# A change to a kernel

A Trainium2 kernel in raw Bass. Each change is traced through the code before it is run; then its result is given, and at the end why.

## The inputs

From the reference program:

~~~python
D_MODEL = 1024
BATCH = 1
SEQ = 512
DEPTH = 2
N_MIXERS = 2
HEAD_DIM_A = 64
DIL_GROUPS = ((128, 1), (512, 4), (2048, 16))
HEADS_PER_GROUP_A = 6
N_HEADS_A = HEADS_PER_GROUP_A * len(DIL_GROUPS)
WIDTH_A = N_HEADS_A * HEAD_DIM_A
N_BUCKETS = 32
T5_MAX_DISTANCE = 1024
N_HEADS_B = 16
QK_NOPE_DIM = 64
QK_ROPE_DIM = 32
V_HEAD_DIM = 64
Q_LORA_RANK = 256
KV_LORA_RANK = 128
WIDTH_B = N_HEADS_B * V_HEAD_DIM
IN_B = Q_LORA_RANK + KV_LORA_RANK + QK_ROPE_DIM + WIDTH_B
ROPE_THETA = 10000.0
Q_BLOCK = 128
DEPTH_A = (DEPTH + N_MIXERS - 1) // N_MIXERS
DEPTH_B = DEPTH // N_MIXERS
DEEPNORM_ALPHA = (2.0 * DEPTH) ** 0.25
DEEPNORM_BETA = (8.0 * DEPTH) ** -0.25
LN_EPS = 1e-5
RMS_EPS = 1e-6
NEG_INF = -1e30
N_META = 16
D_RNN = D_MODEL
LRU_HEADS = 16
LRU_HEAD_DIM = D_RNN // LRU_HEADS
CONV_A = 4
LRU_C = 8.0
D_CONV = D_MODEL
CONV_B = 3
N_GROUPS = 4
EXPERTS_PER_GROUP = 8
N_EXPERTS = N_GROUPS * EXPERTS_PER_GROUP
TOP_K = 2
D_EXPERT = D_MODEL // 2
BLK = 128
def setup_inputs(seed=0):
    out = dict(first_inputs(seed))
    for name, value in second_inputs(seed + 1).items():
        if name != "x":
            out[name + "_2"] = value
    return out
def setup_inputs(seed=0):
    import zlib
    import numpy as np
    out = dict(_drawn_inputs(seed))
    spreads = {}
    factors = {'c': 2.848,
     'rel_bias': 8.0,
     'ada_b': 8.0,
     'a_w_in': 4.845,
     'a_w_out': 6.33,
     'b_w_in': 2.958,
     'b_q_norm': 8.0,
     'b_w_uq': 8.0,
     'b_kv_norm': 8.0,
     'b_w_out': 2.967,
     'lru_conv_b_2': 3.353,
     'lru_b_a_2': 41.419,
     'lru_b_i_2': 21.352,
     'moe_b_group_2': 5.532,
     'moe_b_expert_2': 17.858}
    for name, (base, spread) in spreads.items():
        noise = np.random.default_rng([zlib.crc32(name.encode()), seed]).standard_normal(out[name].shape)
        drawn = base * np.exp(spread * noise) if base else spread * noise
        out[name] = __import__('jax').numpy.asarray(drawn.astype(out[name].dtype))
    for name, factor in factors.items():
        out[name] = (out[name] * factor).astype(out[name].dtype)
    return out
~~~

## The kernel

This version passes the check below. Parts that the changes do not touch are left out, as marked.

~~~python
from contextlib import ExitStack
import numpy as np
import concourse.bass as bass
from concourse import mybir
F32 = mybir.dt.float32
BF16 = mybir.dt.bfloat16
I32 = mybir.dt.int32
U32 = mybir.dt.uint32
ALU = mybir.AluOpType
ACT = mybir.ActivationFunctionType
AX = mybir.AxisListType
P = 128
D = 1024
DC = D // P
S = 512
NT = S // P
META = 16
TM = META + S
GROUPS = 3
HPG = 6
HD = 64
WA = GROUPS * HPG * HD
GW = HPG * HD
GC = GW // P
# ... lines 25 to 28 left out
HB = 16
# ... lines 30 to 53 left out
def constants():
# ... lines 55 to 64 left out
    heads = np.zeros((HPG, GC, P), np.float32)
    for c in range(GC):
        for f in range(P):
            heads[2 * c + f // HD, c, f] = 1.0
# ... lines 69 to 93 left out
TURN = {k: n for n, k in enumerate(STREAM)}
PROWS = {}
_at = 0
for _n, _k in (("c", 8), ("ada_b", 48), ("qn", 2), ("kvn", 1), ("conv_w", 32), ("conv_b", 8), ("b_a", 8),
               ("b_i", 8), ("lam", 8)):
    PROWS[_n] = _at
    _at += _k
NROWS = _at
SC0 = P
def with_router(out, l, order):
    j = []
    for i, t in enumerate(order):
        j += [f"{out}_{t}"] + ([f"router{l}_{order[i - 2]}"] if i > 1 else [])
    return j + [f"router{l}_{t}" for t in order[-2:]] + [f"ranks{l}", f"table{l}"]
def plan_jobs():
    j = ["params", "taps", "mod0_0"] + [f"toep{g}" for g in range(3)] + [f"mod0_{s}" for s in range(1, 4)]
    j += [f"qkv0_{i}" for i in range(10)]
    for u in range(36):
        j += FILL_A.get(u, [])
    j += ["negmax2", "den2", "sgA_7", "sgA_8"]
# ... lines 114 to 123 stand in the diff
        j += [f"uy_{c}", f"ux_{c}"] + ([f"ra_{c - 1}", f"ri_{c - 1}"] if c else [])
    j += ["ra_7", "ri_7"]
    j += with_router("outC", 0, (4, 0, 1, 2, 3))
    for c in range(DC):
        j += [f"cg_{c}", f"cv_{c}", f"bg_{c}"]
    j += with_router("outD", 1, (0, 1, 2, 3))
    return j
FILL_A = {}
for _i in range(10):
    FILL_A.setdefault(2 + 2 * _i, []).append(f"qkv1_{_i}")
    FILL_A.setdefault(26 + _i * 4 // 10, []).append(f"qkv2_{_i}")
for _i, (_l, _s) in enumerate(LATE_MODS):
    FILL_A.setdefault(MOD_AT[_i], []).append(f"mod{_l}_{_s}")
FILL_A[25] = ["gateb0"]
for _i in range(7):
    FILL_A.setdefault(32 + _i * 4 // 7, []).append(f"sgA_{_i}")
for _g in range(2):
    FILL_A[33 + _g] += [f"negmax{_g}", f"den{_g}"]
# ... lines 142 to 150 stand in the diff
            return ctx.enter_context(nc.sbuf_tensor(name, shape, dt))
        def sem(name):
            return ctx.enter_context(nc.semaphore(name))
        ring = sb("ring", [P, SLABS * SLAB])
        arena = sb("arena", [P, 24576])
        lnp = sb("lnp", [P, 2, D])
        gate_b = sb("gate_b", [P, D])
        ident = sb("ident", [P, P])
        ones = sb("ones", [P, P])
        before = sb("before", [P, P], BF16)
        ones_h = sb("ones_h", [P, P], BF16)
        cols = sb("cols", [P, SC0 + 24])
        csilu = sb("csilu", [P, 2, DC])
        mod = sb("mod", [P, 2, 24])
        lamc = sb("lamc", [P, 4, DC])
        half_b = sb("half_b", [P, 2, DC])
        spec = sb("spec", [P, 64])
        expert_of = arena[:, 24528:24560]
        group_of = sb("group_of", [P, NE])
        negm = sb("negm", [P, GROUPS, NT, HPG])
        den = sb("den", [P, GROUPS, NT, HPG])
        nmax = sb("nmax", [P, 8])
        dsum = sb("dsum", [P, 8])
        slot_ids = arena[:, 24448:24488].bitcast(I32)
        slot_tok = arena[:, 24488:24528].bitcast(I32)
        load_i = mod[0:1].rearrange("p l n -> p (l n)")[:, 0:NE].bitcast(I32)
        over_i = sb("over_i", [1, 16], I32)
        gates = sb("gates", [P, 2, 5])
        ps = ctx.enter_context(nc.psum_tensor("ps", [P, 8, 512], F32))
        def at(o, n):
            return arena[:, o:o + n]
        X = at(0, 5 * D).rearrange("p (t d) -> p t d", d=D)
        HT = at(5120, DC * TM).rearrange("p (c t) -> p c t", t=TM)
        R0 = 9344
        qkv_at = [0, R0 + 4608]
        oT_a = at(R0, 9 * S).rearrange("p (c t) -> p c t", t=S)
# ... lines 187 to 193 stand in the diff
        v_g = [at(qkv_at[g % 2] + 3072, NT * GW).rearrange("p (t f) -> p t f", f=GW) for g in range(GROUPS)]
        sg_a = at(qkv_at[1], 9 * S).rearrange("p (c t) -> p c t", t=S)
        rows_m = at(R0 + 9216, 3 * S).rearrange("p (g t) -> p g t", t=S)
        rows_d = at(R0 + 10752, 3 * S).rearrange("p (g t) -> p g t", t=S)
        rows_t = at(R0 + 12288, S)
        rows_s = at(R0 + 12800, S)
        vB = at(0, NT * D).rearrange("p (t f) -> p t f", f=D)
        sgB = at(R0, DC * S).rearrange("p (c t) -> p c t", t=S)
        qB = [at(R0 + 4096 + 512 * i, S) for i in range(4)]
        kB = [at(R0 + 8192 + 512 * i, S) for i in range(4)]
        q_swap = at(R0 + 10240, S)
        krB = at(R0 + 6144, S)
# ... lines 206 to 212 stand in the diff
        gx = at(R0 + 5280, 2 * TM).rearrange("p (c t) -> p c t", t=TM)
        root = at(R0 + 6336, 2 * TM).rearrange("p (c t) -> p c t", t=TM)
        wa_bd = at(R0 + 7392, 4 * P).rearrange("p (t i f) -> p t i f", t=2, i=2)
        upad = at(R0 + 12672, TM + 3)
        tA = at(R0 + 13204, TM)
        tB = at(R0 + 13732, TM)
        xcs = [at(R0 + 8192 + TM * i, TM) for i in range(2)]
        NC_ = S + 2
        zT = at(R0, DC * S).rearrange("p (c t) -> p c t", t=S)
        zpad = [at(R0 + 4224 + 528 * i, NC_) for i in range(2)]
        cgs = [at(R0 + 5280 + 528 * i, NC_) for i in range(2)]
        xe = [at(R0 + D * i, D) for i in range(2)]
        xeT = [at(R0 + 2048 + D * i, D).rearrange("p (c t) -> p c t", t=P) for i in range(2)]
        zg = [at(R0 + 4096 + 512 * i, 512) for i in range(2)]
        hb = [at(R0 + 5120 + 512 * i, 512).rearrange("p (c t) -> p c t", t=P) for i in range(2)]
        yo = [at(R0 + 6144 + D * i, D) for i in range(2)]
        yin = [at(R0 + 2 * D * i, 2 * D).rearrange("p (k d) -> p k d", k=2) for i in range(5)]
        rw = at(R0 + 12288, 2 * DC * 36).rearrange("p (l c n) -> p l c n", l=2, c=DC)
        rb = at(R0 + 12864, 72).rearrange("p (l n) -> p l n", l=2)
        lg = at(R0 + 12936, 5 * 40).rearrange("p (t n) -> p t n", n=40)
# ... lines 233 to 260 left out
        hsel = lnp[0:HPG, 0, 0:GC * P].rearrange("p (c f) -> p c f", f=P)
# ... lines 262 to 264 left out
        bvec = dram("bias_vectors", [HPG, 3, 512])
        x1_d = dram("x1_rows", [S, D])
        h_d = [dram(f"h_rows{l}", [(TM, S)[l], D]) for l in range(2)]
        ya_d = [dram(f"assignment_rows{l}", [2 * (TM, S)[l], D]) for l in range(2)]
# ... lines 269 to 282 left out
        scores_ready, scores_read = sem("scores_ready"), sem("scores_read")
        max_ready, probs_ready = sem("max_ready"), sem("probs_ready")
        pt_ready, pt_copied, pv_done, o_copied = (sem(n) for n in ("pt_ready", "pt_copied", "pv_done", "o_copied"))
# ... lines 286 to 315 left out
        def tokens(tile):
            return slice(0, META) if tile == 4 else slice(META + P * tile, META + P * (tile + 1))
# ... lines 318 to 329 left out
        def turn_bank(n, h):
            return ps[:, 4 + 2 * (n % 2) + h, :]
# ... lines 332 to 353 left out
        def consumed(turn):
# ... lines 355 to 358 left out
            last = {
# ... lines 360 to 370 left out
            return proj_done, JOB[last] + 1
        def source(kind, l, s):
# ... lines 373 to 395 left out
            if kind == "sc_in":
                return cols_(a["sc_w_in_2"][0], D * s[0] + 512 * s[1], 512)
# ... lines 398 to 404 left out
        def expert_slab(turn, w):
            return shaped(turn, DC, FE) if w < 2 else shaped(turn, FC, D)
# ... lines 407 to 409 left out
        def _(sp):
# ... lines 411 to 415 left out
            def experts(l):
                base = TURN[("expert", l, (0, 0))]
                for pair in (0, None):
                    if pair == 0:
# ... lines 420 to 455 left out
        def _(pe):
            count = [0]
            def begin(name, ahead=0):
# ... lines 459 to 462 left out
                return ps[:, 2 * (n % 2), :], ps[:, 2 * (n % 2) + 1, :]
# ... lines 464 to 466 left out
            def product(dst, pairs):
                for i, (w, m) in enumerate(pairs):
                    ins = pe.matmul(dst, w, m, start=i == 0, stop=i == len(pairs) - 1)
                return ins
# ... lines 471 to 500 left out
            def router(l):
                def tile(t):
# ... lines 503 to 507 left out
                    end(product(b0[0:rows_of(t), 0:36], [(HT[:, k, tokens(t)], rw[:, l, k, :]) for k in range(DC)]))
# ... lines 509 to 511 left out
            def chunk(banks, w, cols_, moving, m, lo, hi):
                for b, (s0, s1) in [(banks[0], moving)] if isinstance(moving[0], int) else zip(banks, moving):
                    c0, c1 = max(s0, lo), min(s1, hi)
                    if c0 < c1:
                        ins = product(b[0:m, c0 - s0:c1 - s0], [(w[:, k, cols_], HT[:, k, c0:c1]) for k in range(DC)])
# ... lines 517 to 551 left out
            def gate_rows(l):
                pe.wait_ge(diag_ready, l + 1)
                b0, b1 = begin(f"gateb{l}")
                product(b0, [(ones[:], gate_b[:, 0:512])])
                end(product(b1, [(ones[:], gate_b[:, 512:1024])]))
# ... lines 557 to 565 left out
            for g in range(3):
                b0, _ = begin(f"toep{g}")
                end(product(b0[0:HPG, :], [(relb[0:NB + 1, HPG * g:HPG * (g + 1)], bsel[0:NB + 1, g, :])]))
# ... lines 569 to 573 left out
            def qkv(g, i):
# ... lines 575 to 580 left out
                if t < 2:
                    c = i - 3 * t
                    feature_major(f"qkv{g}_{i}", w, slice(P * c, P * (c + 1)), WHOLE)
                else:
# ... lines 585 to 588 left out
                    end(product(b0[:, 0:GW], [(lhs[k], w[:, k, :]) for k in range(DC)]))
            def sg_a_job(c):
                turn = TURN[("win_a", 0, (3, c // 3))]
                landed(pe, turn)
                feature_major(f"sgA_{c}", shaped(turn, DC, GW), slice(P * (c % 3), P * (c % 3 + 1)), WHOLE)
            def rows_job(name):
# ... lines 595 to 597 left out
                for n in range(NT):
                    ins = pe.transpose(b0[0:HPG, P * n:P * (n + 1)], (negm if name[0] == "n" else den)[:, g, n, :], ident[:])
                end(ins)
            def scores_a(u):
                g, h, n = UNITS_A[u]
# ... lines 603 to 607 left out
                b = ps[:, 4 + u % 2, :]
                lo, c = 64 * (h % 2), h // 2
                q, k = q_g[g][lo:lo + 64, c, :], k_g[g][lo:lo + 64, c, :]
                if g == 0:
                    k0, k1 = max(0, n - 1), min(NT, n + 2)
                    ins = pe.matmul(b[:, 0:P * (k1 - k0)], q[:, P * n:P * (n + 1)], k[:, P * k0:P * k1], start=True, stop=True)
                else:
                    for n in range(NT):
                        t = slice(P * n, P * (n + 1))
                        ins = pe.matmul(b[:, t], q[:, t], k[:, t], start=True, stop=True)
                ins.then_inc(scores_ready, 1)
            def width_a(u):
                g, _, n = UNITS_A[u]
                return 512 if g else P * (min(NT, n + 2) - max(0, n - 1))
            def turn_probs(u, sp, width):
                pe.wait_ge(probs_ready, u + 1)
                if u >= 2:
                    pe.wait_ge(pt_copied, u - 1)
                b = ps[:, (6, 1)[u % 2], :]
                for i in range(width // P):
                    ins = pe.transpose(b[:, P * i:P * (i + 1)], sp[u % 3][:, P * i:P * (i + 1)], ident[:])
# ... lines 629 to 650 stand in the diff
                if u < NUA:
                    scores_a(u)
                for name in FILL_A.get(u, []):
                    if name[:3] == "qkv":
                        qkv(int(name[3]), int(name[5:]))
                    elif name[:3] == "mod":
                        modulation(int(name[3]), int(name[5:]))
                    elif name == "gateb0":
                        gate_rows(0)
                    elif name[:-1] in ("negmax", "den"):
                        rows_job(name)
                    else:
# ... lines 663 to 670 stand in the diff
            sg_a_job(8)
            pe.wait_ge(factors_ready, 1)
            for c in range(9):
                b0, _ = begin(f"fac_{c}")
                end(product(b0, [(hsel[:, c % 3, :], rows_m[0:HPG, c // 3, :])]))
            turns = [TURN[("wout_a", 0, s)] for s in range(3)]
            for t in turns:
                landed(pe, t)
            parts = [(shaped(turns[k // 4], 4 if k < 8 else 1, D), k % 4) for k in range(9)]
            taken(pe, "fac_7")
            taken(pe, "fac_8")
            pe.wait_ge(pt_copied, NUA)
            pe.wait_ge(o_copied, 9)
            t0 = TURN[("win_b", 0, 0)]
            w = shaped(t0, DC, 416)
            out_and_turn(1, 0, range(NT), lambda t: token_major(f"outA_{t}", t, lambda k: oT_a[:, k, P * t:P * (t + 1)], parts),
                         early=[(f"lat_{c}", t0, w, slice(P * c, P * (c + 1)), WHOLE) for c in range(2)])
            ht_wait(pe, 1)
            for c in range(4):
                feature_major(f"lat_{c}", w, slice(P * c, P * c + (P if c < 3 else ROPE)), WHOLE, m=P if c < 3 else ROPE)
            pe.wait_ge(lat_sq, 3)
            b0, _ = begin("rms0")
            end(product(b0, [(ones[:], sgB[:, 0, :]), (ones[:], sgB[:, 1, :])]))
            b0, _ = begin("rms1")
            end(product(b0, [(ones[:], sgB[:, 2, :])]))
            gate_rows(1)
            def sg_b_job(c):
                turn = TURN[("win_b", 0, 1 + c // 4)]
                landed(pe, turn)
                feature_major(f"sgB_{c}", shaped(turn, DC, 512), slice(P * (c % 4), P * (c % 4 + 1)), WHOLE)
            for c in range(2):
                sg_b_job(c)
            tkv, tq_ = TURN[("ukv", 0, 0)], TURN[("uq", 0, 0)]
            landed(pe, tkv)
            landed(pe, tq_)
            wkv = slab(tkv)[:, 0:2048]
            wv = wkv.rearrange("p (h x f) -> p h x f", h=HB, x=2)
            wq = shaped(tq_, 2, HB * QW)
            pe.wait_ge(lat_ready, 3)
            for t in range(NT):
                b0, b1 = begin(f"vB_{t}")
                for h, b in enumerate((b0, b1)):
                    ins = pe.matmul(b, latB[:, 2, P * t:P * (t + 1)], wv[:, 8 * h:8 * h + 8, 1, :], start=True, stop=True)
                end(ins)
            def qn_kn(h):
                b0, _ = begin(f"qn_{h}")
# ... lines 717 to 728 stand in the diff
                        pe.wait_ge(kr_ready, 5)
                        taken(pe, "vB_2")
                        taken(pe, "vB_3")
                    pe.wait_ge(qr_ready, h + 1)
                    taken(pe, f"kn_{h}")
                pe.wait_ge(scores_read, U - 1)
                b = ps[:, 4 + U % 2, :]
# ... lines 736 to 761 stand in the diff
            for t in turns:
                landed(pe, t)
            parts_b = [(shaped(turns[k // 4], 4, D), k % 4) for k in range(DC)]
            start_out("outB_0", 0, 0, lambda k: oT_b[:, k, 0:P], parts_b)
            pe.wait_ge(o_copied, 17)
            pe.wait_ge(meta_in, 16)
            turn_tile(2, 4)
            out_and_turn(2, 1, range(NT), lambda t: token_major(f"outB_{t}", t, lambda k: oT_b[:, k, P * t:P * (t + 1)],
                                                                [(shaped(turns[k // 4], 4, D), k % 4) for k in range(DC)]),
                         early=[(f"{n}_0", t, shaped(t, DC, 512), slice(0, P), BOTH)
                                for n, t in (("uy", TURN[("lru_in", 0, 0)]), ("ux", TURN[("lru_in", 0, 2)]))])
            ht_wait(pe, 2)
            def lru_gates(c):
                pe.wait_ge(bd_in[c % 2], 16 * 4 * (c // 2 + 1))
                pe.wait_ge(xc_ready, c + 1)
                for i, name in enumerate(("ra", "ri")):
                    b0, b1 = begin(f"{name}_{c}")
                    for h, b in enumerate((b0, b1)):
                        ins = pe.matmul(b[:, 0:264], wa_bd[:, c % 2, i, :], xcs[c % 2][:, 264 * h:264 * h + 264], start=True, stop=True)
                    end(ins)
            for c in range(DC):
                for s, name in ((c // 4, "uy"), (2 + c // 4, "ux")):
                    turn = TURN[("lru_in", 0, s)]
                    landed(pe, turn)
                    feature_major(f"{name}_{c}", shaped(turn, DC, 512), slice(P * (c % 4), P * (c % 4 + 1)), BOTH)
# ... lines 787 to 793 left out
            parts_c = [(shaped(turns[k // 4], 4, D), k % 4) for k in range(DC)]
# ... lines 795 to 797 left out
            out_and_turn(3, 2, (4, 0, 1, 2, 3), lambda t: token_major(f"outC_{t}", t, lambda k: yT[:, k, tokens(t)],
                                                                      [(shaped(turns[k // 4], 4, D), k % 4) for k in range(DC)]),
                         router(0), hold=True)
            def route(l):
# ... lines 802 to 804 left out
                for t in tiles:
                    product(b0[:, NE * t:NE * (t + 1)], [(before[:], ohb[:, t, :])] + [(ones_h[:], ohb[:, s, :]) for s in range(t)])
                end(product(b0[:, 160:192], [(ones_h[:], ohb[:, s, :]) for s in tiles]))
# ... lines 808 to 814 left out
            def turn_slots(E, par):
                pe.wait_ge(xe_landed[par], (E - par) * 8 + 16)
                pe.wait_ge(xet_copied, E)
                for c in range(DC):
                    ins = pe.transpose(ps[:, c // 4, P * (c % 4):P * (c % 4 + 1)], xe[par][:, P * c:P * (c + 1)], ident[:])
                ins.then_inc(xe_used, 1)
            def up_down(w, src, dst):
                for f in range(FC):
                    ins = product(dst[:, P * f:P * (f + 1)], [(w[:, k, P * f:P * (f + 1)], src[:, k, :]) for k in range(DC)])
                return ins
            def down(w, par):
                for h in range(2):
                    ins = product(ps[:, 6 + h, :], [(hb[par][:, k, :], w[:, k, 512 * h:512 * h + 512]) for k in range(FC)])
                return ins
            def expert(l, e, par, base, with_next=True):
# ... lines 830 to 837 left out
                g, u = ps[:, 2 + 2 * par, :], ps[:, 3 + 2 * par, :]
# ... lines 839 to 846 left out
                for k in range(FC):
                    if k % 2 == 0:
                        pe.wait_ge(hb_ready, E * 2 + 1 + k // 2)
                    for h in range(2):
                        ins = pe.matmul(ps[:, 6 + h, :], hb[par][:, k, :], w[:, k, 512 * h:512 * h + 512], start=k == 0, stop=k == FC - 1)
                ins.then_inc(y_ready, 1)
            def over_blocks(l):
# ... lines 854 to 856 left out
                for j in range(NOVER):
                    with pe.If(n_over > j):
                        pe.wait_ge(o["x"], 16 * (j + 1))
                        for c in range(DC):
                            ins = pe.transpose(ps[:, c // 4, P * (c % 4):P * (c % 4 + 1)], xe[0][:, P * c:P * (c + 1)], ident[:])
# ... lines 862 to 864 left out
                        up_down(expert_slab(base, 0), xeT[0], ps[:, 2, :]).then_inc(o["g"], 1)
                        up_down(expert_slab(base + 1, 1), xeT[0], ps[:, 3, :]).then_inc(o["g"], 1)
# ... lines 867 to 890 left out
            start_early([(f"{n}_0", t, shaped(t, DC, 512), slice(0, P), HALVES)
# ... lines 892 to 894 left out
            for c in range(DC):
                for t, name in ((1, "cg"), (2, "cv"), (0, "bg")):
                    turn = TURN[("sc_in", 0, (t, c // 4))]
                    landed(pe, turn)
                    feature_major(f"{name}_{c}", shaped(turn, DC, 512), slice(P * (c % 4), P * (c % 4 + 1)),
# ... lines 900 to 905 left out
            out_and_turn(5, 4, range(NT), lambda t: token_major(f"outD_{t}", t, lambda k: zT[:, k, P * t:P * (t + 1)],
                                                                [(shaped(turns[k // 4], 4, D), k % 4) for k in range(DC)]),
# ... lines 908 to 912 left out
        ztmp = at(R0 + 13056, D)
        O_LAST = {}
        for u, (g, h, n) in enumerate(UNITS_A):
            O_LAST[3 * g + h // 2] = u
        for p_ in range(8):
            O_LAST[9 + p_] = NUA + 8 * p_ + 7
# ... lines 919 to 921 left out
        def job_bank(name, n=512):
            return ps[:, bank(name), 0:n]
        def job_pair(name, n=512):
            return ps[:, bank(name):bank(name) + 2, 0:n]
# ... lines 926 to 932 left out
        def _(act):
# ... lines 934 to 953 left out
            def turn_copy(k, t):
# ... lines 955 to 958 left out
                if k >= 2:
                    ins = act.activation(HT[:, 0:4, tokens(t)], src[:, 0:4 * r].rearrange("p (c t) -> p c t", t=r), ACT.Copy)
# ... lines 961 to 984 left out
            taken(act, "mod0_2")
            taken(act, "mod0_3")
            for t in range(NT):
                turn_copy(0, t)
            def qkv_out(g, i):
                name = f"qkv{g}_{i}"
                done(act, name)
                if i == 0 and g == 2:
                    act.wait_ge(pv_done, 24)
                if i < 6:
                    dst = (q_g if i < 3 else k_g)[g][:, i % 3, :]
                    src = job_bank(name)
                    if g:
                        dst, src = tiles4(dst), by_residue(src)
                    free(act.activation(dst, src, ACT.Copy), name)
                else:
                    free(act.activation(v_g[g][:, i - 6, :], job_bank(name, GW), ACT.Copy), name)
            def silu_tanh(name, dst, n=512):
                done(act, name)
# ... lines 1004 to 1013 stand in the diff
                if u < NUA:
                    g, h, n = UNITS_A[u]
                    act.wait_ge(max_ready, u + 1)
                    sp = scores_sb[u % 3]
                    if g == 0:
                        w = P * (min(NT, n + 2) - max(0, n - 1))
                        act.activation(sp[:, 0:w], sp[:, 0:w], ACT.Exp, bias=negm[:, 0, n, h:h + 1],
                                       accum_out=den[:, 0, n, h:h + 1]).then_inc(probs_ready, 1)
                    else:
                        for n in range(NT):
                            t = slice(P * n, P * (n + 1))
                            ins = act.activation(sp[:, t], sp[:, t], ACT.Exp, bias=negm[:, g, n, h:h + 1],
                                                 accum_out=den[:, g, n, h:h + 1])
                            if n < NT - 1:
                                mark(ins)
                        ins.then_inc(probs_ready, 1)
                for name in FILL_A.get(u, []):
                    if name[:3] == "qkv":
                        qkv_out(int(name[3]), int(name[5:]))
                    elif name[:3] == "sgA":
                        if name == "sgA_0":
                            act.wait_ge(pv_done, 30)
                        silu_tanh(name, sg_a[:, int(name[4:]), :])
                if u >= 1:
                    pt_copy(u - 1, pt_a)
            act.wait_ge(fac_in, 1)
            act.activation(at(R0 + 9216, 3 * S)[0:HPG, :], at(R0 + 9216, 3 * S)[0:HPG, :], ACT.Exp).then_inc(fac_exp, 1)
            for c in (7, 8):
                silu_tanh(f"sgA_{c}", sg_a[:, c, :])
            normed_and_turned(1, 0, range(NT))
            for c in range(3):
                done(act, f"lat_{c}")
                act.activation(sgB[:, c, :], job_bank(f"lat_{c}"), ACT.Square).then_inc(lat_sq, 1)
            act.wait_ge(kr_ready, 1)
            for i in range(4):
                act.activation(kB[i][NOPE:QW, :], krB[0:ROPE, :], ACT.Copy).then_inc(kr_ready, 1)
            for i in range(2):
                taken(act, f"rms{i}")
                act.activation(tmp_b[i], tmp_b[i], ACT.Sqrt).then_inc(rms_sd, 1)
            for c in range(2):
                silu_tanh(f"sgB_{c}", sgB[:, c, :])
            act.wait_ge(x1_out, 64)
            for t in range(NT):
                done(act, f"vB_{t}")
                free(act.activation(halves(vB[:, t, :]), job_pair(f"vB_{t}"), ACT.Copy), f"vB_{t}")
            def qn_kn_out(h):
# ... lines 1060 to 1068 stand in the diff
            for u in range(NUB + 2):
                if u < NUB:
                    U = NUA + u
                    act.wait_ge(max_ready, U + 1)
# ... lines 1073 to 1080 stand in the diff
            normed_and_turned(2, 1, range(NT))
            def lru_decay(c):
                if c >= 2:
                    act.wait_ge(yT_ready, c - 1)
                for name, dst, hbias in ((f"ra_{c}", sT, 0), (f"ri_{c}", gx, 1)):
                    done(act, name)
                    free(act.activation(halves(dst[:, c % 2, :]), job_pair(name, 264), ACT.Tanh, scale=0.5,
                                        bias=half_b[:, hbias, c:c + 1]), name)
                taken(act, f"ra_{c}")
                mark(act.activation(root[:, c % 2, :], sT[:, c % 2, :], ACT.Tanh, scale=lamc[:, 0, c:c + 1], bias=lamc[:, 0, c:c + 1]))
                settle()
                act.activation(sT[:, c % 2, :], sT[:, c % 2, :], ACT.Exp, scale=lamc[:, 1, c:c + 1], bias=lamc[:, 1, c:c + 1])\
                   .then_inc(s_ready, 1)
                act.activation(root[:, c % 2, :], root[:, c % 2, :], ACT.Sqrt, scale=-1.0).then_inc(root_ready, 1)
            for c in range(DC):
                done(act, f"uy_{c}")
                if c:
                    taken(act, f"uy_{c - 1}")
                act.activation(halves(tA), job_pair(f"uy_{c}", 264), ACT.Square).then_inc(gelu_sq, 1)
                act.wait_ge(gelu_in, c + 1)
# ... lines 1101 to 1104 left out
                free(act.activation(halves(upad[:, 3:TM + 3]), job_pair(f"ux_{c}", 264), ACT.Copy), f"ux_{c}")
# ... lines 1106 to 1109 left out
            def xet_copy(E, par, first=False):
                act.wait_ge(xe_used, E + 1)
                if not first:
                    act.wait_ge(up_ready, E - 1)
                act.activation(xeT[par], ps[:, 0:2, :].rearrange("p a (b c) -> p (a b) c", c=P), ACT.Copy).then_inc(xet_copied, 1)
            def expert(l, e, par, with_next=True):
# ... lines 1116 to 1120 left out
                act.activation(zg[par], ps[:, 2 + 2 * par, :], ACT.Tanh, scale=0.5).then_inc(tanh_ready, 1)
                if with_next:
                    xet_copy(E + 1, 1 - par, first=isinstance(E, int) and E + 1 < 2)
# ... lines 1124 to 1126 left out
                act.activation(halves(yo[par]), ps[:, 6:8, :], ACT.Copy).then_inc(yo_ready, 1)
            def experts(l):
                xet_copy(NE * l, 0, first=l == 0)
# ... lines 1130 to 1139 left out
                for j in range(NOVER):
                    with act.If(n_over > j):
                        act.wait_ge(o["xt"], j + 1)
                        act.activation(xeT[0], ps[:, 0:2, :].rearrange("p a (b c) -> p (a b) c", c=P), ACT.Copy).then_inc(o["xc"], 1)
                        act.wait_ge(o["g"], 2 * j + 1)
                        act.activation(zg[0], ps[:, 2, :], ACT.Tanh, scale=0.5).then_inc(o["t"], 1)
# ... lines 1146 to 1150 left out
                        act.activation(halves(yo[0]), ps[:, 6:8, :], ACT.Copy).then_inc(o["yo"], 1)
# ... lines 1152 to 1160 left out
            for c in range(DC):
# ... lines 1162 to 1164 left out
                free(act.activation(halves(cgs[c % 2]), job_pair(f"cg_{c}", 257), ACT.Copy), f"cg_{c}")
# ... lines 1166 to 1171 left out
        def _(vec):
# ... lines 1173 to 1259 left out
            def affine_last(l, t):
# ... lines 1261 to 1264 left out
                step(vec.tensor_tensor(x, x, lnp[:, 0, :], ALU.mult))
                vec.wait_ge(ln_done, n)
                vec.tensor_tensor(x, x, lnp[:, 1, :], ALU.add).then_inc(ln_done, 1)
# ... lines 1268 to 1277 left out
            for s in range(4):
# ... lines 1279 to 1281 left out
                if s == 1:
                    for g in range(3):
                        done(vec, f"toep{g}")
                        free(vec.tensor_copy(brow[0:HPG, g, :], job_bank(f"toep{g}")[0:HPG, :]), f"toep{g}")
# ... lines 1286 to 1290 left out
            def scores_max_a(u):
                g, h, n = UNITS_A[u]
                vec.wait_ge(scores_ready, u + 1)
# ... lines 1294 to 1297 left out
                b, sp = ps[:, 4 + u % 2, :], scores_sb[u % 3]
                if g == 0:
                    k0, k1 = max(0, n - 1), min(NT, n + 2)
                    w = P * (k1 - k0)
                    o = P * (k0 - n + 1)
                    vec.scalar_tensor_tensor(sp[:, 0:w], b[:, 0:w], HD ** -0.5, backwards(bias0[:, h, 384 - o - w:384 - o]), ALU.mult, ALU.add)\
# ... lines 1304 to 1306 left out
                else:
                    vec.scalar_tensor_tensor(tiles4(sp), tiles4(b), HD ** -0.5, spread(backwards(bias12[g - 1][:, h, :]), 1, NT),
# ... lines 1309 to 1311 left out
            def o_copy_a(pair):
                vec.wait_ge(pv_done, O_LAST[pair] + 1)
                g = pair // 3
                src, dst = ps[:, (7, 3)[pair % 2], :], oT_a[:, pair, :]
# ... lines 1316 to 1321 left out
            def rows_copy(name):
                g = int(name[-1])
                done(vec, name)
                src, d = job_bank(name)[0:HPG, :], (rows_m if name[0] == "n" else rows_d)[0:HPG, g, :]
# ... lines 1326 to 1334 left out
            for u in range(NUA + 2):
                if u < NUA:
                    scores_max_a(u)
                elif u == NUA:
                    gate_o((0, 1, 2))
                if u + 1 in MOD_AT:
                    modulation_sum(*LATE_MODS[MOD_AT.index(u + 1)])
# ... lines 1342 to 1358 left out
            for u in range(NUA - 1, NUA + 2):
                if u in O_AT and u >= NUA - 1:
# ... lines 1361 to 1367 left out
            m_, d_, t_, s_ = rows_m[0:HPG], rows_d[0:HPG], rows_t[0:HPG, :], rows_s[0:HPG, :]
# ... lines 1369 to 1443 left out
            settle()
            for c, (gain, i) in enumerate(((col("qn", 0), 0), (col("qn", 1), 0), (col("kvn"), 1))):
                vec.scalar_tensor_tensor(latB[:, c, :], latB[:, c, :], gain, tmp_b[i], ALU.mult, ALU.mult).then_inc(lat_ready, 1)
            vec.wait_ge(lat_ready, 3)
            for c in range(2):
                silu_times(f"sgB_{c}", sgB[:, c, :], 9 + c)
            def swap_q(h):
                taken(vec, f"qn_{h}")
                if h:
                    vec.wait_ge(qr_ready, h)
                vec.stream_shuffle(q_swap[NOPE:QW, :], qB[h % 4][NOPE:QW, :], SWAP).then_inc(q_swapped, 1)
            def scores_max_b(U):
                vec.wait_ge(scores_ready, U + 1)
                step(vec.tensor_reduce(nmax[:, U % 4:U % 4 + 1], ps[:, 4 + U % 2, :], AX.X, ALU.max, negate=True))
                vec.tensor_scalar(nmax[:, 4 + U % 4:5 + U % 4], nmax[:, U % 4:U % 4 + 1], SCALE_B, None, ALU.mult).then_inc(max_ready, 1)
            def probs_b(U):
                vec.wait_ge(scores_read, U + 1)
                step(vec.reciprocal(dsum[:, 4 + U % 4:5 + U % 4], dsum[:, U % 4:U % 4 + 1]))
                vec.tensor_scalar(scores_sb[U % 3], scores_sb[U % 3], dsum[:, 4 + U % 4:5 + U % 4], None, ALU.mult).then_inc(probs_ready, 1)
            def o_copy_b(pair):
# ... lines 1464 to 1470 stand in the diff
            taken(vec, "sgB_6")
            taken(vec, "sgB_7")
            for u in range(NUB + 1):
                if u < NUB:
# ... lines 1475 to 1482 stand in the diff
            vec.wait_ge(x1_back, 16)
            turn_copy(2, 4)
            finish_and_turn(2, range(NT), lambda t: gated_residual(1, t, f"outB_{t}"))
            mark(vec.memset(upad[:, 0:3], 0.0))
            settle()
            def lru_scan(c):
                taken(vec, f"ri_{c}")
                step(vec.scalar_tensor_tensor(gx[:, c % 2, :], gx[:, c % 2, :], 1.0, xcs[c % 2], ALU.add, ALU.mult))
                vec.wait_ge(s_ready, c + 1)
                vec.wait_ge(root_ready, c + 1)
                step(vec.scalar_tensor_tensor(root[:, c % 2, :], sT[:, c % 2, :], 1.0, root[:, c % 2, :], ALU.add, ALU.mult))
                step(vec.tensor_tensor(gx[:, c % 2, :], gx[:, c % 2, :], root[:, c % 2, :], ALU.mult))
                step(vec.tensor_tensor_scan(sT[:, c % 2, :], sT[:, c % 2, :], gx[:, c % 2, :], 0.0, ALU.mult, ALU.add))
                vec.scalar_tensor_tensor(yT[:, c, :], sT[:, c % 2, :], 0.25, yT[:, c, :], ALU.mult, ALU.mult).then_inc(yT_ready, 1)
            for c in range(DC):
                name = f"uy_{c}"
                done(vec, name)
                vec.wait_ge(gelu_sq, c + 1)
                step(vec.tensor_scalar(tA, tA, 0.044715, 1.0, ALU.mult, ALU.add))
                vec.tensor_tensor(halves(tB), halves(tA), job_pair(name, 264), ALU.mult).then_inc(gelu_in, 1)
# ... lines 1503 to 1608 left out
            def expert(l, e, par):
                E = NE * l + e
                vec.wait_ge(tanh_ready, E + 1)
                vec.scalar_tensor_tensor(zg[par], zg[par], 1.0, ps[:, 2 + 2 * par, :], ALU.add, ALU.mult).then_inc(zg_ready, 1)
# ... lines 1613 to 1616 left out
                up = ps[:, 3 + 2 * par, :].rearrange("p (c t) -> p c t", t=P)
                z = zg[par].rearrange("p (c t) -> p c t", t=P)
                for h in range(2):
                    f = slice(2 * h, 2 * h + 2)
                    vec.scalar_tensor_tensor(hb[par][:, f, :], z[:, f, :], 0.5, up[:, f, :], ALU.mult, ALU.mult).then_inc(hb_ready, 1)
            def experts(l):
# ... lines 1623 to 1631 left out
                for j in range(NOVER):
                    with vec.If(n_over > j):
                        vec.wait_ge(o["t"], j + 1)
                        vec.scalar_tensor_tensor(zg[0], zg[0], 1.0, ps[:, 2, :], ALU.add, ALU.mult).then_inc(o["z"], 1)
                        vec.wait_ge(o["z"], j + 1)
                        vec.wait_ge(o["g"], 2 * j + 2)
                        vec.scalar_tensor_tensor(hb[0], zg[0].rearrange("p (c t) -> p c t", t=P), 0.5,
                                                 ps[:, 3, :].rearrange("p (c t) -> p c t", t=P), ALU.mult, ALU.mult)\
# ... lines 1640 to 1681 left out
        def _(pool):
# ... lines 1683 to 1705 left out
            pool.dma_start(bvec, brow[0:HPG, :, :]).then_inc(bvec_out, 16)
            pool.wait_ge(bvec_out, 16)
            pool.dma_start(bias0, bass.AP(bvec.tensor, 0, [[1, P], [1536, HPG], [1, 384]])).then_inc(toep_in, 16)
            for g in (1, 2):
                pool.dma_start(bias12[g - 1], bass.AP(bvec.tensor, 512 * g + P, [[1, P], [1536, HPG], [1, P]])).then_inc(toep_in, 16)
            LNP = [(a["ln_g"][0], a["ln_b"][0]), (a["ln_g"][1], a["ln_b"][1])] + [
                (a["ln_g_2"][l, i], a["ln_b_2"][l, i]) for l in range(2) for i in range(2)]
            def load_lnp(l):
                for i in range(2):
                    v = LNP[l][i]
                    pool.dma_start(lnp[:, i, :], bass.AP(v.tensor, v.offset, [[0, P], [1, D]])).then_inc(lnp_in, 16)
            def affine(l, t):
# ... lines 1718 to 1724 left out
                mark(pool.tensor_tensor(x, x, lnp[0:r, 0, :], ALU.mult))
                settle()
                pool.tensor_tensor(x, x, lnp[0:r, 1, :], ALU.add).then_inc(ln_done, 1)
# ... lines 1728 to 1730 left out
            pool.wait_ge(pv_done, NUA)
# ... lines 1732 to 1740 left out
            for h in range(HB):
# ... lines 1742 to 1747 left out
            pool.wait_ge(pv_done, NUA + NUB)
# ... lines 1749 to 1751 left out
            def load_bd(c):
                if c >= 2:
                    done(pool, f"ri_{c - 2}")
                for i, w in enumerate((a["lru_w_a_2"], a["lru_w_i_2"])):
                    for h in range(2):
                        s = slice(64 * h, 64 * h + 64)
# ... lines 1758 to 1862 left out
def kernel(**inputs):
# ... lines 1864 to 1875 left out
    out = nc.dram_tensor("out_0_dram", (1, S, D), F32, kind="ExternalOutput").ap()
# ... lines 1877 to 1879 left out
~~~

## The check

Each version is built for the chip and then run in the instruction-level simulator with its race detector on. The run must end, and the outputs must be finite and agree with the reference within bounds. A version can fail by a data race, a semaphore race, a deadlock, NaN or inf, wrong values, a read of memory that it has not written, or a refusal by the build. The simulator fills memory that was never written with NaN and refuses most reads of bytes that still belong to an earlier tile.

## Change 1, to the kernel above

~~~diff
--- before.py
+++ after.py
@@ -114,10 +114,10 @@
     j += [f"fac_{c}" for c in range(9)]
     j += [f"outA_{t}" for t in range(NT)]
     j += [f"lat_{c}" for c in range(4)] + ["rms0", "rms1"] + ["gateb1", "sgB_0", "sgB_1"] + [f"vB_{t}" for t in range(NT)]
-    for h in range(3):
+    for h in range(4):
         j += [f"qn_{h}", f"kn_{h}"]
     j += [f"sgB_{c}" for c in range(2, DC)]
-    for h in range(3, HB):
+    for h in range(4, HB):
         j += [f"qn_{h}", f"kn_{h}"]
     j += [f"outB_{t}" for t in range(NT)]
     for c in range(DC):
@@ -142,9 +142,14 @@
 JOBS = plan_jobs()
 JOB = {n: i for i, n in enumerate(JOBS)}
 assert len(JOB) == len(JOBS)
-UNITS_A = [(0, h, n) for h in range(HPG) for n in range(NT)] + [(g, h, None) for g in (1, 2) for h in range(HPG)]
+UNITS_A = [(0, 2 * c + i, n) for c in range(GC) for n in range(NT) for i in range(2)] + \
+    [(g, h, None) for g in (1, 2) for h in range(HPG)]
 NUA = len(UNITS_A)
 NUB = HB * NT
+def unit_b(u):
+    return 2 * (u // 8) + u % 2, u % 8 // 2
+def head_ahead(u, at):
+    return 2 * (u // 8 + 1) + at.index(u % 8) if u >= 8 and u // 8 < HB // 2 - 1 and u % 8 in at else None
 def build(nc, a, out):
     with ExitStack() as ctx:
         def sb(name, shape, dt=F32):
@@ -187,7 +192,7 @@
         bias0 = at(R0 + 9216, HPG * 384).rearrange("p (h j) -> p h j", j=384)
         bias12 = [at(R0 + 11520 + 768 * g, HPG * P).rearrange("p (h j) -> p h j", j=P) for g in range(2)]
         scores_sb = [at(R0 + 13056 + 512 * i, 512) for i in range(3)]
-        pt_a = [at(4608, 512), at(R0 + 14592, 512)]
+        pt_a = [at(4608, 512), at(R0 + 14592, 512), lnp[:, 1, 0:512], lnp[:, 1, 512:D]]
         x_first = at(qkv_at[1], NT * D).rearrange("p (t d) -> p t d", d=D)
         q_g = [at(qkv_at[g % 2], GC * S).rearrange("p (c t) -> p c t", t=S) for g in range(GROUPS)]
         k_g = [at(qkv_at[g % 2] + 1536, GC * S).rearrange("p (c t) -> p c t", t=S) for g in range(GROUPS)]
@@ -206,7 +211,7 @@
         latB = at(R0 + 6656, 3 * S).rearrange("p (c t) -> p c t", t=S)
         rot = at(R0 + 11264, 2 * S).rearrange("p (c t) -> p c t", t=S)
         tmp_b = [at(R0 + 12288, S), at(R0 + 12800, S)]
-        pt_b = [at(4096, 512), at(R0 + 14592, 512)]
+        pt_b = [at(4096, 512), at(R0 + 14592, 512), at(4608, 512), at(R0 + 10752, 512)]
         oT_b = HT[:, :, META:TM]
         yT = at(R0, DC * TM).rearrange("p (c t) -> p c t", t=TM)
         sT = at(R0 + 4224, 2 * TM).rearrange("p (c t) -> p c t", t=TM)
@@ -629,22 +634,22 @@
                 ins.then_inc(pt_ready, 1)
             def pv_a(u):
                 g, h, n = UNITS_A[u]
-                pe.wait_ge(pt_copied, u + 1)
-                pair = (3 * g + h // 2)
-                first = h % 2 == 0 and (n or 0) == 0
-                if first and pair >= 2:
+                pe.wait_ge(pt_copied, u + 2)
+                pair = 3 * g + h // 2
+                if (n or 0) == 0 and pair >= 2:
                     pe.wait_ge(o_copied, pair - 1)
-                o = ps[64 * (h % 2):64 * (h % 2) + 64, (7, 3)[pair % 2], :]
-                pT = pt_a[u % 2]
-                hs = slice(HD * h, HD * (h + 1))
+                o = ps[:, (7, 3)[pair % 2], :]
                 if g == 0:
                     k0, k1 = max(0, n - 1), min(NT, n + 2)
-                    ins = product(o[:, P * n:P * (n + 1)], [(v_g[g][:, k, hs], pT[:, P * (k - k0):P * (k - k0 + 1)]) for k in range(k0, k1)])
+                    terms = [(P * n, k, P * (k - k0), k == k0, k == k1 - 1) for k in range(k0, k1)]
                 else:
-                    for n in range(NT):
-                        t = slice(P * n, P * (n + 1))
-                        ins = pe.matmul(o[:, t], v_g[g][:, n, hs], pT[:, t], start=True, stop=True)
-                ins.then_inc(pv_done, 1)
+                    terms = [(P * k, k, P * k, True, True) for k in range(NT)]
+                for q, k, p, first, last in terms:
+                    for i in range(2):
+                        ins = pe.matmul(o[64 * i:64 * i + 64, q:q + P], v_g[g][:, k, HD * (h + i):HD * (h + i + 1)],
+                                        pt_a[(u + i) % 4][:, p:p + P], start=first, stop=last)
+                        if k == terms[-1][1]:
+                            ins.then_inc(pv_done, 1)
             for i in range(10):
                 qkv(0, i)
             for u in range(NUA + 2):
@@ -663,8 +668,8 @@
                         sg_a_job(int(name[4:]))
                 if 1 <= u <= NUA:
                     turn_probs(u - 1, scores_sb, width_a(u - 1))
-                if u >= 2:
-                    pv_a(u - 2)
+                if u >= 3 and u % 2:
+                    pv_a(u - 3)
             rows_job("negmax2")
             rows_job("den2")
             sg_a_job(7)
@@ -717,12 +722,12 @@
                 end(product(b0[0:QW, :], [(wq[:, k, QW * h:QW * (h + 1)], latB[:, k, :]) for k in range(2)]))
                 b0, _ = begin(f"kn_{h}")
                 end(product(b0[0:NOPE, :], [(wv[:, h, 0, :], latB[:, 2, :])]))
-            for h in range(3):
+            for h in range(4):
                 qn_kn(h)
             for c in range(2, DC):
                 sg_b_job(c)
             def scores_b(u):
-                h, t = u // NT, u % NT
+                h, t = unit_b(u)
                 U = NUA + u
                 if t == 0:
                     if h == 0:
@@ -736,26 +741,30 @@
                 pe.matmul(b, qB[h % 4][0:QW, P * t:P * (t + 1)], kB[h % 4][0:QW, :], start=True, stop=True)\
                   .then_inc(scores_ready, 1)
             def pv_b(u):
-                h, t = u // NT, u % NT
+                h, t = unit_b(u)
                 U = NUA + u
-                pe.wait_ge(pt_copied, U + 1)
+                pe.wait_ge(pt_copied, U + 2)
                 pair = h // 2 + 9
-                if h % 2 == 0 and t == 0:
+                if t == 0:
                     pe.wait_ge(o_copied, pair - 1)
-                o = ps[64 * (h % 2):64 * (h % 2) + 64, (7, 3)[pair % 2], :]
-                product(o[:, P * t:P * (t + 1)], [(vB[:, k, HD * h:HD * (h + 1)], pt_b[U % 2][:, P * k:P * (k + 1)]) for k in range(NT)])\
-                    .then_inc(pv_done, 1)
+                o = ps[:, (7, 3)[pair % 2], P * t:P * (t + 1)]
+                for k in range(NT):
+                    for i in range(2):
+                        ins = pe.matmul(o[64 * i:64 * i + 64, :], vB[:, k, HD * (h + i):HD * (h + i + 1)],
+                                        pt_b[(U + i) % 4][:, P * k:P * (k + 1)], start=k == 0, stop=k == NT - 1)
+                        if k == NT - 1:
+                            ins.then_inc(pv_done, 1)
             taken(pe, "vB_2")
             taken(pe, "vB_3")
             for u in range(NUB + 3):
                 if u < NUB:
                     scores_b(u)
-                if u % 4 == 2 and u // 4 + 3 < HB:
-                    qn_kn(u // 4 + 3)
+                if head_ahead(u, (1, 3)):
+                    qn_kn(head_ahead(u, (1, 3)))
                 if 2 <= u < NUB + 2:
                     turn_probs(NUA + u - 2, scores_sb, 512)
-                if u >= 3:
-                    pv_b(u - 3)
+                if u >= 4 and u % 2 == 0:
+                    pv_b(u - 4)
             pe.wait_ge(pt_copied, NUA + NUB)
             pe.wait_ge(o_copied, 16)
             turns = [TURN[("wout_b", 0, s)] for s in range(2)]
@@ -1004,10 +1013,10 @@
                 act.activation(dst, job_bank(name, n), ACT.Tanh, scale=0.5).then_inc(silu_ready, 1)
             def pt_copy(U, pT):
                 act.wait_ge(pt_ready, U + 1)
-                if U >= 2:
-                    act.wait_ge(pv_done, U - 1)
+                if U >= 4:
+                    act.wait_ge(pv_done, U - 3)
                 w = 512 if U >= NUA or UNITS_A[U][0] else P * (min(NT, UNITS_A[U][2] + 2) - max(0, UNITS_A[U][2] - 1))
-                act.activation(pT[U % 2][:, 0:w], ps[:, (6, 1)[U % 2], 0:w], ACT.Copy).then_inc(pt_copied, 1)
+                act.activation(pT[U % 4][:, 0:w], ps[:, (6, 1)[U % 2], 0:w], ACT.Copy).then_inc(pt_copied, 1)
             for i in range(10):
                 qkv_out(0, i)
             for u in range(NUA + 1):
@@ -1060,9 +1069,9 @@
                 for name, dst, n in ((f"qn_{h}", qB[h % 4], QW), (f"kn_{h}", kB[h % 4], NOPE)):
                     done(act, name)
                     if h >= 4:
-                        act.wait_ge(scores_ready, NUA + NT * (h - 3))
+                        act.wait_ge(scores_ready, NUA + 8 * (h // 2 - 1))
                     free(act.activation(dst[0:n, :], job_bank(name)[0:n, :], ACT.Copy), name)
-            for h in range(3):
+            for h in range(4):
                 qn_kn_out(h)
             for c in range(2, DC):
                 silu_tanh(f"sgB_{c}", sgB[:, c, :])
@@ -1073,8 +1082,8 @@
                     act.wait_ge(pt_ready, U - 2)
                     act.activation(scores_sb[U % 3], ps[:, 4 + U % 2, :], ACT.Exp, bias=nmax[:, 4 + U % 4:5 + U % 4],
                                    scale=SCALE_B, accum_out=dsum[:, U % 4:U % 4 + 1]).then_inc(scores_read, 1)
-                if u % 4 == 2 and u // 4 + 3 < HB:
-                    qn_kn_out(u // 4 + 3)
+                if head_ahead(u, (1, 3)):
+                    qn_kn_out(head_ahead(u, (1, 3)))
                 if u >= 2:
                     pt_copy(NUA + u - 2, pt_b)
             turn_copy(2, 4)
@@ -1464,7 +1473,7 @@
                 vec.wait_ge(pv_done, O_LAST[pair] + 1)
                 vec.scalar_tensor_tensor(oT_b[:, pair - 9, :], ps[:, (7, 3)[pair % 2], :], 0.5, sgB[:, pair - 9, :],
                                          ALU.mult, ALU.mult).then_inc(o_copied, 1)
-            for h in range(3):
+            for h in range(4):
                 swap_q(h)
             for c in range(2, DC):
                 silu_times(f"sgB_{c}", sgB[:, c, :], 9 + c)
@@ -1475,8 +1484,8 @@
                     scores_max_b(NUA + u)
                 if u >= 1:
                     probs_b(NUA + u - 1)
-                if u % 4 == 3 and u // 4 + 3 < HB:
-                    swap_q(u // 4 + 3)
+                if head_ahead(u, (2, 4)):
+                    swap_q(head_ahead(u, (2, 4)))
                 if u >= 12 and (u - 12) % 8 == 0 and (u - 12) // 8 < 7:
                     o_copy_b(9 + (u - 12) // 8)
             o_copy_b(16)
~~~

### Trace

1. The diff, hunk by hunk.
- `plan_jobs`: `qn_3`, `kn_3` move ahead of `sgB_2..7`.
- `UNITS_A`: group 0 alternates the two heads of a pair; `unit_b` and `head_ahead` are new.
- `pt_a`: four buffers, two of them in `lnp[:, 1]`. `pt_b`: four, adding arena 4608..5120 and R0+10752..11264.
- `pv_a`, `pv_b`: one call serves two units, accumulating in both halves of bank 7 or 3, with two `pv_done` increments.
- PE loops: pv only at odd `u` (A) or even `u` (B). `qn_kn`, `qn_kn_out` and `swap_q` go by `head_ahead`, with four heads before the loop.
- `pt_copy`: `pv_done` wait U-3, slot U%4. `qn_kn_out`: new `scores_ready` wait.

2. Do the A pairings match? u = 8c+2n+i for group 0, so u=0,1 are heads 0,1 at n=0, and u=22,23 are heads 4,5 at n=3. Units 24..35 run through heads 0..5 twice. Every even u has an even h, and u+1 has h+1 with the same n, so the windows k0..k1 and their offsets in the two buffers agree. `O_LAST` gives 7, 15, 23, 25, ..., 35, as under the old order. The values `pv_done` 24 and 30 still end groups 0 and 1.

3. Are increments and slots exact in A? Group 0, n=0 has k=0,1; the increments come at k=1 for i=0 and then i=1, two in all. A middle n=1 has k=0..2 and increments at k=2. In groups 1 and 2, k=3 increments twice. `pt_copy(4)` waits `pv_done` 1, unit 0's last matmul. `pt_copy(5)` waits 2. In general U-3 means unit U-4, the slot's last reader, has finished. TensorE matmuls complete in program order, so the final increment covers the earlier reads.

4. Can the accumulation lose data? The i=0 and i=1 chains interleave in one bank with `start=first`. The Trainium skill's PSUM page says `first_mm` clears the bank only on the quadrants written. Here i=0 writes partitions 0..63 and i=1 writes 64..127, so neither clears the other. Within one half, n's chain finishes before n+1 starts, and a clear leaves the finished columns' data. In `pv_b` each half runs k=0..3 alone in its quadrants. Output starts 0 and 64 are legal, and the operands are [128,64] and [128,128].

5. Does A deadlock? PE loop 3: scores 3, turn 2, then `pv_a(0)` waits `pt_copied` 2, given at ScalarE loop 2. ScalarE loop 5 copies unit 4 and needs `pv_done` 1, from PE loop 3; loop 7 copies unit 6 and needs 3, from PE loop 5. The last trip, u=37, runs `pv_a(34)` after `pt_copied` 36, whose unit was turned in loop 36. `O_LAST` units finish at loop `O_LAST`+2, as formerly, so the vector copies find them at the same place. `qkv_out(2,0)` in ScalarE loop 26 needs 24, from PE loop 25. `sgA_0` in loop 32 needs 30, from PE loop 31.

6. Does banks' sharing change? Even units' pv moves one loop later; none moves earlier. A pair's first call waits `o_copied` pair-1, which frees the bank used two pairs before. `gateb0` takes two banks at loop 25; whichever parity it has, the pv behind it now comes at loop 27 with a wait for two copies instead of one.

7. Who else holds `lnp[:, 1]` in A? `hsel` is `lnp[0:HPG, 0, 0:384]`, the other half. It is read by the `fac_c` matmuls after the loop, so a correct `load_lnp(0)`, which writes row 0 first on Pool's queue, must already be held until the factor jobs, behind every pv. Should `relb`, `bsel` or `brow` lie there, the toeplitz matmuls and the awaited `bvec_out` DMA precede the first probability copies. Lines 262 to 264 and the scratch of `modulation_sum` are left out; this is an exposure that the printed lines do not close entirely.

8. Are the added `pt_b` places free? `vB` ends at 4096 and HT begins at 5120, so 4608..5120 is unused save as `pt_a[0]`. Its first B write, U=38, waits `pv_done` 35, which covers unit 32, the last user of `pt_a[0]`. X's tile 4 covers 4096..5120; the Pool wait `pv_done, NUA + NUB` stands before the later loads, though the meta load itself is not printed. In B, `q_swap` ends at R0+10752 and `rot` starts at R0+11264, so the fourth buffer fills the gap exactly. `rows_d` lay there, but its reads end before the A output. Lines 233 to 260 are unseen.

9. B indices. u=0..7 give heads 0,1 and t=0,0,1,1,2,2,3,3. `head_ahead(9)` = 4, (11) = 5, (17) = 6, ..., (49) = 14, (51) = 15; below 8 and from 56 it is None. The PE begins match the job list: heads 0..3, sgB_2..7, heads 4..15. Moving two jobs preserves parity. No returned head is 0, so the truth test is sound.

10. Query and key slots. Head 4 enters slot 0 after `scores_ready` NUA+8, which is heads 0,1 finished; head 6 waits NUA+16, for heads 2,3. PE loop 9 has already issued unit 8, so the first wait can be met. `qB[3]` is R0+5632..6144, below `krB`; `kB[3]` ends where `q_swap` starts.

11. The rotation chain. `swap_q(3)` before the loop waits `qr_ready` 3, from Pool's h=2. `swap_q(4)` in vector loop 10 needs `qn_4` taken, ScalarE loop 9. `swap_q(5)` in loop 12 follows ScalarE loop 11. PE's `qr_ready` waits come at u=16 and 17. Pool's lines 1742 to 1747 are not printed, but the order h=0..15 is kept.

12. Does B deadlock? PE loop 4 runs `pv_b(0)` on `pt_copied` NUA+2, unit 1 turned in loop 3. Middle, PE loop 20: `pv_b(16)` is pair 11 and waits `o_copied` 10, from vector loop 12, which needed unit 7 of PE loop 10. ScalarE's copy of unit 17 in loop 19 needs unit 13 finished, PE loop 16. The last trip u=66 runs `pv_b(62)`, reaching `pv_done` NUA+64; `o_copy_b(16)` then proceeds and PE's wait for 17 is met. Pair 16's start, loop 60, needs 15, from vector loop 52.

13. Weighing: counts, slots, quadrants and job order all agree, and no cycle appears. The riskiest new access is `pt_a[2]` and `pt_a[3]` in `lnp[:, 1]`; within the printed code `act.wait_ge(pv_done, U - 3)` guards their reuse, and `hsel` holds back the next parameter load. The remaining doubt is an unseen alias there or at R0+10752. The forecast is a pass.

Verdict before the run: it passes the check (chance of passing: 84 in 100).

### Result

The version passed the check. It also gave the right result on a Trainium2 chip.

## Why change 1 passed

A near version failed with a data race:

~~~text
RaceCondition: Single-core race (core 0)
WRITE(arena) without proper synchronization with prior op READ(arena) which is PE instruction #206, but this WRITE is only synchronized with PE instructions through #201.
Prior Instruction I-934 :  PE Matmult out=[dt.float32@ps_set+3840:[[4096, 64], [1, 128]]] in=[dt.float32@arena_set+4864:[[24576, 128], [1, 128]], dt.float32@arena_set+4224:[[24576, 128], [1, 64]]] start_tensor_calc=False stop_tensor_calc=True tile_size=(128, 64) tile_position=(0, 0)  update:S[pv_done]++1
[cut]
~~~

From that version to this one:

~~~diff
--- before.py
+++ after.py
@@ -193,5 +193,5 @@
         bias12 = [at(R0 + 11520 + 768 * g, HPG * P).rearrange("p (h j) -> p h j", j=P) for g in range(2)]
         scores_sb = [at(R0 + 13056 + 512 * i, 512) for i in range(3)]
-        pt_a = [at(4608, 512), at(R0 + 14592, 512), at(4096, 512), at(3584, 512)]
+        pt_a = [at(4608, 512), at(R0 + 14592, 512), lnp[:, 1, 0:512], lnp[:, 1, 512:D]]
         x_first = at(qkv_at[1], NT * D).rearrange("p (t d) -> p t d", d=D)
         q_g = [at(qkv_at[g % 2], GC * S).rearrange("p (c t) -> p c t", t=S) for g in range(GROUPS)]
~~~

The riskiest place is storage for two more probability buffers while group 0's values are live. `v_g[0]` starts at `qkv_at[0]` + 3072 and fills arena 3072..4608.

The near version's `at(4096, 512), at(3584, 512)` lie wholly inside it. The message fits. The read at `arena_set+4224` is 3072 + 3·384, head 0's values for key tile 3. The other operand, 4864, is 4608 + 256 in `pt_a[0]`, and output 3840 is bank 7 plus 256. That is unit 4 (head 0, n=2).

The writer is not named. Likely it is unit 6's copy into slot 2: 256 wide, 4096..4352, after `act.wait_ge(pv_done, U - 3)` with value 3, while unit 4 raises 5. That wait protects a slot's earlier reader, unit 2, and not values beneath it. Unit 2's copy would also overwrite values before their use, which ordering alone would not repair.

`lnp[:, 1, 0:512], lnp[:, 1, 512:D]` leave the arena. `hsel` uses `lnp` row 0. The printed `pool.wait_ge(pv_done, NUA)` covers all A reads, but the call of `load_lnp` is left out, so whether this wait holds back the load is not shown.

The trace in hindsight. The forecast was right. Steps 3 and 7 decided it: four exact slots, then the search for other users of `lnp[:, 1]`. The trace never set the two buffers against `v_g[0]`, the neighbour that broke the near version.

Step 6 is false: "the pv behind it now comes at loop 27". The fill of loop 25 precedes `if u >= 3 and u % 2`, so `pv_a(22)` follows `gateb0` in loop 25 itself.

Steps 7 and 13 let `hsel` hold back the parameter load. That was inferred from unseen calls, and the printed `pool.wait_ge(pv_done, NUA)` was not cited. Steps 8 and 11 also rest partly on left-out lines.

The simulator run reported no conflict in `lnp[:, 1]` or at R0+10752 and no fault in the rotation chain; the chip run gave right values.

To carry over. When a buffer ring is made deeper by placing slots in existing storage, compare each new address range with every tensor live during the loop. The ring's own reuse wait orders a slot's earlier readers, not the readers of another tensor under it that come after the counted matmul.
